# A change to a kernel

A Trainium2 kernel in Tile. Each change is traced through the code before it is run; then its result is given, and at the end why.

## The inputs

From the reference program:

~~~python
D_MODEL = 1024
BATCH = 1
SEQ = 1024
DEPTH = 2
DEC_BATCH = 8
DEC_SEQ = 16
PAST_LEN = 2048
CHUNK = 64
Q_BLOCK = 128
N_MIX_LAYERS = (DEPTH + 1) // 2
N_POOL_LAYERS = DEPTH // 2
A_DK = 128
A_DV = 128
A_HEADS = (D_MODEL // 2) // A_DV
A_W = A_HEADS * A_DK
B_DQK = 64
B_DV = 2 * B_DQK
B_HEADS = (D_MODEL // 2) // B_DV
B_W = B_HEADS * B_DV
IN_COLS = 4 * A_W + 3 * B_W
MIX_W = A_HEADS * A_DV + B_W
POOL_WINDOWS = (2, 4, 8, 16)
POOL_GROUP = D_MODEL // len(POOL_WINDOWS)
POOL_HIST = max(POOL_WINDOWS) - 1
D_FF = 256 * math.ceil(8 * D_MODEL / 3 / 256)
CONV_W = 3
NUM_BUCKETS = 32
MAX_DISTANCE = 128
DN_ALPHA = (2 * DEPTH) ** 0.25
DN_BETA = (8 * DEPTH) ** -0.25
LN_EPS = 1e-5
RMS_EPS = 1e-6
kernel_name = "hgrn2_diffattn_pool_convffn_stream"
_drawn_inputs = setup_inputs
def setup_inputs(seed: int = 0) -> dict:
    key = jax.random.key(seed)
    ks = jax.random.split(key, 24)
    nrm = lambda k, shape, s: jax.random.normal(k, shape, jnp.float32) * s
    return {
        "x_prompt": nrm(ks[0], (BATCH, SEQ, D_MODEL), 1.0),
        "x_sample": nrm(ks[1], (DEC_BATCH, DEC_SEQ, D_MODEL), 1.0),
        "cache_k": nrm(ks[2], (N_MIX_LAYERS, DEC_BATCH, PAST_LEN, B_HEADS, 2 * B_DQK), 1.0),
        "cache_v": nrm(ks[3], (N_MIX_LAYERS, DEC_BATCH, PAST_LEN, B_HEADS, B_DV), 1.0),
        "state_hgrn": nrm(ks[4], (N_MIX_LAYERS, DEC_BATCH, A_HEADS, A_DK, A_DV), 0.5),
        "state_pool": nrm(ks[5], (N_POOL_LAYERS, DEC_BATCH, POOL_HIST, D_MODEL), 1.0),
        "state_ffn_conv": nrm(ks[6], (DEPTH, DEC_BATCH, CONV_W - 1, D_FF), 1.0),
        "w_in_ab": nrm(ks[7], (N_MIX_LAYERS, D_MODEL, IN_COLS), D_MODEL ** -0.5),
        "w_out_ab": nrm(ks[8], (N_MIX_LAYERS, MIX_W, D_MODEL), DN_BETA * MIX_W ** -0.5),
        "lb_logits": nrm(ks[9], (N_MIX_LAYERS, A_W), 0.5),
        "hgrn_norm_g": 1.0 + nrm(ks[10], (N_MIX_LAYERS, A_W), 0.02),
        "diff_lambda": nrm(ks[11], (N_MIX_LAYERS, 4, B_DQK), 0.1),
        "diff_norm_g": 1.0 + nrm(ks[12], (N_MIX_LAYERS, B_DV), 0.02),
        "rel_bias": nrm(ks[13], (NUM_BUCKETS, B_HEADS), 0.2),
        "pool_w": nrm(ks[14], (N_POOL_LAYERS, len(POOL_WINDOWS), POOL_GROUP, POOL_GROUP), DN_BETA * POOL_GROUP ** -0.5),
        "pool_scale": 1.0 + nrm(ks[15], (N_POOL_LAYERS, D_MODEL), 0.02),
        "ffn_w_up": nrm(ks[16], (DEPTH, D_MODEL, 2 * D_FF), D_MODEL ** -0.5),
        "ffn_conv_w": nrm(ks[17], (DEPTH, CONV_W, D_FF), CONV_W ** -0.5),
        "ffn_conv_b": nrm(ks[18], (DEPTH, D_FF), 0.01),
        "ffn_w_down": nrm(ks[19], (DEPTH, D_FF, D_MODEL), DN_BETA * D_FF ** -0.5),
        "ln1_g": 1.0 + nrm(ks[20], (DEPTH, D_MODEL), 0.02),
        "ln1_b": nrm(ks[21], (DEPTH, D_MODEL), 0.01),
        "ln2_g": 1.0 + nrm(ks[22], (DEPTH, D_MODEL), 0.02),
        "ln2_b": nrm(ks[23], (DEPTH, D_MODEL), 0.01),
    }
def setup_inputs(seed=0):
    import zlib
    import numpy as np
    out = dict(_drawn_inputs(seed))
    spreads = {}
    factors = {'hgrn_norm_g': 8.0,
     'diff_norm_g': 8.0,
     'pool_scale': 8.0,
     'ffn_conv_b': 8.0,
     'ln1_b': 3.829,
     'ln2_b': 4.102}
    for name, (base, spread) in spreads.items():
        noise = np.random.default_rng([zlib.crc32(name.encode()), seed]).standard_normal(out[name].shape)
        drawn = base * np.exp(spread * noise) if base else spread * noise
        out[name] = __import__('jax').numpy.asarray(drawn.astype(out[name].dtype))
    for name, factor in factors.items():
        out[name] = (out[name] * factor).astype(out[name].dtype)
    return out
~~~

## The kernel

This version passes the check below. Parts that the changes do not touch are left out, as marked.

~~~python
import math
from contextlib import ExitStack
import numpy as np
import concourse.bass as bass
import concourse.tile as tile
from concourse import mybir
from concourse._compat import with_exitstack
F32 = mybir.dt.float32
F32R = mybir.dt.float32r
BF16 = mybir.dt.bfloat16
U8 = mybir.dt.uint8
AF = mybir.ActivationFunctionType
# ... lines 13 to 16 left out
D = 1024
SEQ = 1024
NS = 8
TS = 16
NTOK = SEQ + NS * TS
NT = NTOK // 128
NPT = SEQ // 128
KD = D // 128
FF = 2816
NF = FF // 128
PAST = 2048
H = 4
DQ = 64
ALPHA = 4.0 ** 0.25
LAM_INIT = 0.8 - 0.6 * math.exp(0.0)
LN_EPS = 1e-5
RMS_EPS = 1e-6
WINDOWS = (2, 4, 8, 16)
HIST = 15
NEG = -1e30
CHUNKS = ((0, 384), (384, 384), (768, 384))
# ... lines 38 to 43 stand in the diff
R1, R2, S3, R3, S4, R4, R5 = 1.523, 1.7, 5, 1.924, 6, 0.553, 1.669
def rel_bucket(rel):
    base = np.where(rel > 0, 16, 0)
    n = np.abs(rel)
    nf = np.maximum(n, 1).astype(np.float32)
    large = 8 + (np.log(nf / np.float32(8)) / np.float32(math.log(16.0)) * np.float32(8)).astype(np.int32)
    large = np.minimum(large, 15)
    return base + np.where(n < 8, n, large)
def shape_constants():
    c = {}
    c["ident"] = np.eye(128, dtype=np.float32)
# ... lines 55 to 89 left out
        same = s // 16 == t // 16
# ... lines 91 to 98 left out
def hybrid_stream_kernel(ctx: ExitStack, tc: tile.TileContext, i, o, k):
# ... lines 100 to 105 left out
    dr = ctx.enter_context(tc.tile_pool(name="dr", bufs=1, space=DRAM))
    wp = pool_of(ctx, "w", 4)
# ... lines 108 to 115 left out
    def x_parts(stack):
        xp = pool_of(stack, "xp", 1, side="right")
        return [xp.tile([128, KD, NTOK], F32R, name=n) for n in ("xh", "xl")]
    x1_s = ctx.enter_context(ExitStack())
    xh, xl = x_parts(x1_s)
    def bank(shape, name):
        return ps.tile(shape, F32, tag="b", name=name)
    def mm(out, a, b, start, stop):
        nc.tensor.matmul(out, a, b, start=start, stop=stop, skip_group_check=True)
    def mm3(out, ah, al, bh, bl, first, last):
        mm(out, ah, bh, first, False)
        mm(out, ah, bl, False, False)
        mm(out, al, bh, False, last)
    def tr(out, in_, n=128):
        nc.tensor.matmul(out, in_, ident[:n, :n], is_transpose=True)
    def split(hi, lo, src, sub=None):
        nc.scalar.copy(hi, src)
        (sub or nc.vector).tensor_tensor(lo, src, hi, ALU.subtract)
    def raw_tile(name="raw"):
        return wp.tile([128, 1024], F32, tag="raw", name=name, bufs=3)
    def split_half(src, sub=None):
        hi = wp.tile([128, 512], F32R, tag="wh", name="hi", bufs=8)
        lo = wp.tile([128, 512], F32R, tag="wl", name="lo", bufs=8)
        split(hi, lo, src, sub or nc.gpsimd)
        return hi, lo
    def load_blocks(src, n, sub=None):
        raw = raw_tile()
        nc.sync.dma_start(raw.rearrange("p (a b) -> p a b", a=src.shape[1]), src)
        return split_blocks(raw, n, sub)
    def split_blocks(raw, n, sub=None):
        hs, ls = [], []
        w = 1024 // n
        for c in range(2):
            hi, lo = split_half(raw[:, 512 * c:512 * c + 512], sub)
            hs += [hi[:, a:a + w] for a in range(0, 512, w)]
            ls += [lo[:, a:a + w] for a in range(0, 512, w)]
        return hs, ls
    def load_cols(w, c0, sub=None):
        hs, ls = [], []
        for q in range(2):
            h, lo = load_blocks(w[:, 4 * q:4 * q + 4, c0:c0 + 256], 4, sub)
            hs += h
            ls += lo
# ... lines 159 to 161 left out
    def load_up(l, c0, sub=None):
        return load_blocks(up_cols(l, c0), 8, sub)
    def load_dn(l, f):
        return load_blocks(i["ffn_w_down"][l, f * 128:(f + 1) * 128, :].unsqueeze(1), 2)
    def to_xt(src, t0):
        for j in range(0, KD, 4):
            p = bank([128, 4, 128], "pxt")
            for q in range(4):
                tr(p[:, q, :], src[:, (j + q) * 128:(j + q + 1) * 128])
            split(xh[:, j:j + 4, t0:t0 + 128], xl[:, j:j + 4, t0:t0 + 128], p)
# ... lines 172 to 175 left out
    def rms_scale(ss, n):
        nc.scalar.activation(ss, ss, AF.Sqrt, scale=1.0 / n, bias=eps[:ss.shape[0], 1:2])
# ... lines 178 to 194 left out
    def store_rows():
        while rows_due:
            nc.sync.dma_start(*rows_due.pop(0))
    def ln_apply():
        while ln_due:
            ln_due.pop(0)()
    def layer_norm_last(lnp, acc_t, sums, g_bc, b_bc, out):
        st = lnp.tile([128, 4], F32, tag="lnst", name="st", bufs=3)
        xg = raw_tile("xg")
# ... lines 204 to 208 left out
        for j in range(2):
            cs = slice(512 * j, 512 * j + 512)
            nc.vector.scalar_tensor_tensor(acc_t[:, cs], xg[:, cs], st[:, 2:3], b_bc[:, cs], ALU.mult, ALU.add)
            nc.sync.dma_start(out[:, cs], acc_t[:, cs])
    def add_res(acc_t, cs, p, sum_col, alpha=ALPHA):
        nc.vector.scalar_tensor_tensor(acc_t[:, cs], acc_t[:, cs], alpha, p, ALU.mult, ALU.add, accum_out=sum_col)
    def bcast(pool, src, tag, name, bufs=1):
        t = pool.tile([128, D], F32, tag=tag, name=name, bufs=bufs)
        nc.sync.dma_start(t, src.partition_broadcast(128))
        return t
    def drain(g):
        for _ in g:
            pass
    def chain(*gens):
        for g in gens:
            yield from g
    def weave(main, side, per_step, skip=0):
        due = 0.0
        for n, _ in enumerate(main):
            if n >= skip:
                due += per_step
            while due >= 1.0:
                due -= 1.0
                next(side, None)
    fm_scr = dr.tile([NT, 128, 3, H, 128], F32, name="fm_scr")
# ... lines 234 to 239 left out
    t4_scr = [dr.tile([4, 2, 128, NTOK // 2], F32, name=f"t4_scr{l}") for l in range(2)]
# ... lines 241 to 243 left out
    def tm_unit(w, t, out):
        a = t * 128
        for kk in range(KD):
            mm3(out, xh[:, kk, a:a + 128], xl[:, kk, a:a + 128], w[0][kk], w[1][kk], kk == 0, kk == KD - 1)
            if kk == 3:
                yield
    def tm_group(st, name, c0, j, along=None, sub=None):
        w = load_cols(w_in, c0 + 256 * j, sub)
        cs = slice(256 * j, 256 * j + 256)
        for t0 in range(0, NT, 3):
            sg = st.tile([128, 3, 256], F32, tag="sg", name="sg")
            for tt in range(3):
                p = bank([128, 256], "ptm")
                for _ in tm_unit(w, t0 + tt, p):
# ... lines 258 to 265 left out
            if name == "ag":
                nc.scalar.activation(sg, sg, AF.Silu)
                nc.gpsimd.tensor_tensor(sg, sg, ga[:, cs].unsqueeze(1).to_broadcast([128, 3, 256]), ALU.mult)
            nc.sync.dma_start(
                tm_scr[name][j][t0 * 128:(t0 + 3) * 128, :].rearrange("(t p) c -> p t c", p=128), sg)
            if name in ("bk", "bv"):
                op, os_ = (o["k_p"], o["k_s"]) if name == "bk" else (o["v_p"], o["v_s"])
                m = min(3, NPT - t0)
                nc.sync.dma_start(
                    op[0, 0].rearrange("(t p) h c -> p t (h c)", p=128)[:, t0:t0 + m, cs], sg[:, 0:m, :])
                if m < 3:
                    nc.sync.dma_start(os_[0].rearrange("b q h c -> (b q) (h c)")[:, cs], sg[:, 2, :])
# ... lines 278 to 290 left out
    def fm_group(st, c0, which):
        wh, wl = load_cols(w_in, c0)
        for j in range(2):
            h = (c0 % 512) // 128 + j
            c = slice(j * 128, j * 128 + 128)
            z = st.tile([128, NTOK], F32, tag="fs", name="z", bufs=1)
            for (a, n) in CHUNKS:
                p = bank([128, n], "pfm")
                for kk in range(KD):
                    mm3(p, wh[kk][:, c], wl[kk][:, c], xh[:, kk, a:a + n], xl[:, kk, a:a + n],
                        kk == 0, kk == KD - 1)
                    if kk in (2, 5):
# ... lines 303 to 321 left out
    def setup_table(sa):
# ... lines 323 to 326 left out
        pt = bank([H, 384], "pt")
# ... lines 328 to 331 left out
    def setup_bias_loads(sa, pa):
# ... lines 333 to 336 left out
        for h in range(H):
            src = t_scr[h:h + 1, 0:256]
            nc.scalar.dma_start(hk[:, h, :], bass.AP(src.tensor, src.offset, [[1, 128], [1, 256]]))
            src = t_scr[h:h + 1, 112:272]
            for c in range(2):
                r0 = 32 * h + 16 * c
                nc.scalar.dma_start(hs[r0:r0 + 16, :], bass.AP(src.tensor, src.offset, [[1, 16], [1, 144]]))
        return flips, hk, hs
    def setup_bias(bias, flips, hk, hs):
        for h in range(H):
            pb = bank([128, 256], "pb")
# ... lines 348 to 350 left out
        pb = bank([128, 144], "pb")
        mm(pb, flips[:, 1, :], hs, True, True)
        nc.vector.tensor_copy(sbias, pb)
    def setup_lambda(ac):
        r = raw_tile("lam")
# ... lines 356 to 365 left out
        pl = bank([128, 1], "pl")
# ... lines 367 to 373 left out
    def setup_conv(l):
        r = raw_tile("r")
        for q, c0 in enumerate(range(0, FF, 1024)):
            n = min(1024, FF - c0)
            a, cs = 32 * q, slice(c0, c0 + n)
            nc.scalar.dma_start(r[a:a + 16, 0:n], i["state_ffn_conv"][l].rearrange("b j f -> (b j) f")[:, cs])
            nc.scalar.dma_start(r[a + 16:a + 19, 0:n], i["ffn_conv_w"][l][:, cs])
            nc.scalar.dma_start(r[a + 19:a + 20, 0:n], i["ffn_conv_b"][l:l + 1, cs])
        yield
        for q, c0 in enumerate(range(0, FF, 1024)):
            a, m = 32 * q, min(8, (FF - c0) // 128)
            pp = bank([128, m, 20], "pp")
# ... lines 386 to 390 left out
    def heads_prompt(sa, pa, bias, nlam, gb):
        head = {}
        live = {}
        def dup(n, h, g):
            assert (n, h // 2) in done
            dst = pa.tile([128, 4, 2, 2, DQ], F32, tag="dup", name="dup", bufs=2)
            hcs = slice((h % 2) * 128, (h % 2) * 128 + 128)
            src = tm_scr[n][h // 2][g * 512:(g + 1) * 512, hcs].rearrange("(t p) (c d) -> p t c d", p=128, c=2)
            for r in range(2):
                for c in range(2):
                    nc.sync.dma_start(dst[:, :, c, r, :], src[:, :, c, :])
            return dst
        def prep(h, g):
            if g == 0:
                hcs = slice((h % 2) * 128, (h % 2) * 128 + 128)
# ... lines 406 to 413 left out
            _, kh, kl, qs, _, _ = head[h]
            cols = slice(g * 512, (g + 1) * 512)
            kdup = dup("bk", h, g)
            qdup = dup("bq", h, g)
            for c in range(2):
                p = bank([128, 4, 128], "pkt")
                for t in range(4):
                    tr(p[:, t, :], kdup[:, t, c].rearrange("p r d -> p (r d)"))
                split(kh[:, c, cols], kl[:, c, cols], p.rearrange("p t c -> p (t c)"))
                p = bank([128, 4, 128], "pqt")
# ... lines 424 to 430 left out
        def scores(h, t):
            _, kh, kl, qs, _, _ = head[h]
            n = (t + 1) * 128
            parts = [(c0, min(512, n - c0)) for c0 in range(0, n, 512)]
            lsum = sa.tile([128, 2, 2], F32, tag="lsum", name="lsum")
            pr = []
            for c in range(2):
# ... lines 438 to 440 left out
                for j, (c0, w) in enumerate(parts):
                    s = bank([128, w], "s")
# ... lines 443 to 451 left out
                if len(parts) == 2:
# ... lines 453 to 455 left out
                for j, (c0, w) in enumerate(parts):
# ... lines 457 to 460 left out
            if len(parts) == 2:
# ... lines 462 to 467 left out
            A = pr[0]
            nc.vector.scalar_tensor_tensor(A[:, 0:n], pr[1][:, 0:n], f, A[:, 0:n], ALU.mult, ALU.add)
            live[h, t] = [A, rl]
        def transposes(h, t):
            A = live[h, t][0]
            ats = []
            for s0 in range(0, t + 1, 4):
                m = min(4, t + 1 - s0)
                p = bank([128, 4, 128], "pat")
                for j in range(m):
                    tr(p[:, j, :], A[:, (s0 + j) * 128:(s0 + j + 1) * 128])
                at = sa.tile([128, 4, 128], F32, tag="at", name="at", bufs=4)
# ... lines 480 to 482 left out
        def values(h, t):
            vt, _, _, _, ob, ssb = head[h]
            _, rl, ats = live.pop((h, t))
            po = bank([128, 128], "po")
# ... lines 487 to 676 left out
    def load_first_block():
        parts = [raw_tile("fm0").rearrange("p (w h t) -> p w h t", w=2, h=H) for _ in range(2)]
# ... lines 679 to 681 left out
    def hgrn(hg, hc, fm0, v0, before_last):
        masks = hc.tile([128, 8, 128], U8, name="masks")
        mraw = raw_tile()
# ... lines 685 to 691 left out
        def begin(bi):
            if bi == NPT:
                fm, v = fm0, v0
            else:
                fm = hg.tile([128, 3, H, 128], F32, tag="fm", name="fm", bufs=3)
                v = hg.tile([128, H, 128], F32, tag="v", name="v", bufs=3)
                load_block(bi, fm, v)
                fm = [fm[:, w] for w in range(3)]
            sf = hg.tile([128, H, 128], F32, tag="sf", name="sf", bufs=3)
            sc = hg.tile([128, H, 128], F32, tag="sc", name="sc", bufs=3)
            nc.gpsimd.memset(sc, 0.0)
            blk[bi] = dict(q=fm[0], P=fm[1], k=fm[2], v=v, sf=sf, sc=sc)
        def level_prep(bi, mi):
            B = blk[bi]
            q, P, kf, sf = B["q"], B["P"], B["k"], B["sf"]
# ... lines 707 to 725 left out
            B["qk", mi] = qk
        def put(bi, mi):
            B = blk[bi]
            mask = masks[:, mi:mi + 1, :].to_broadcast([128, H, 128])
            if mi == 7:
                p = bank([128, H, 128], "psc")
                for h in range(H):
                    mm(p[:, h, :], B["k"][:, h, :], B["q"][:, h, :], True, True)
                nc.vector.copy_predicated(B["sc"], mask, p)
                return
            m = LEVELS[mi]
            def second(x):
                return x.rearrange("p h (b two j) -> p h b two j", two=2, j=m)[:, :, :, 1, :]
            qk = B["qk", mi]
            p = bank([128, H, 64], "psc")
            if m < 32:
                for h in range(H):
                    mm(p[:, h, :].rearrange("p (b j) -> p b j", j=m), qk[:, h, :], second(qk)[:, h], True, True)
                nc.vector.copy_predicated(second(B["sc"]), second(mask), p.rearrange("p h (b j) -> p h b j", j=m))
            else:
                for b in range(64 // m):
                    r = slice(2 * m * b, 2 * m * b + m)
                    for h in range(H):
                        mm(p[r, h, m * b:m * b + m], qk[:, h, r], qk[:, h, 2 * m * b + m:2 * m * b + 2 * m], True, True)
                for b in range(64 // m):
                    r = slice(2 * m * b, 2 * m * b + m)
                    nc.scalar.copy(B["sc"][r, :, 2 * m * b + m:2 * m * b + 2 * m], p[r, :, m * b:m * b + m])
        def edge_prep(bi):
            B = blk[bi]
            qb = hg.tile([128, H, 128], F32, tag="qb", name="qb")
            kb = hg.tile([128, H, 128], F32, tag="kb", name="kb")
            nc.scalar.activation(qb, B["P"], AF.Exp)
            nc.scalar.activation(kb, B["sf"], AF.Exp)
# ... lines 759 to 763 left out
            nc.vector.tensor_tensor(kb, kb, B["k"], ALU.mult)
            nc.vector.tensor_tensor(qb, qb, B["q"], ALU.mult)
            B.update(qb=qb, kb=kb, fl=fl)
        def edge_tr(bi):
            B = blk[bi]
            pk = bank([128, H, 128], "pk")
            for h in range(H):
                tr(pk[:, h, :], B["kb"][:, h, :])
            kt = hg.tile([128, H, 128], F32, tag="kt", name="kt")
            nc.scalar.copy(kt, pk)
            B["kt"] = kt
# ... lines 775 to 780 left out
        def outputs(bi):
            B = blk.pop(bi)
            po = bank([128, H, 128], "po")
            for h in range(H):
                mm(po[:, h, :], B["sc"][:, h, :], B["v"][:, h, :], True, False)
                mm(po[:, h, :], B["qb"][:, h, :], S[:, h, :], False, True)
            pS = bank([128, H, 128], "pS")
            for h in range(H):
                mm(pS[:, h, :], B["kt"][:, h, :], B["v"][:, h, :], True, True)
            for h in range(H):
                nc.vector.scalar_tensor_tensor(S[:, h, :], S[:, h, :], B["fl"][:, h, 0:1], pS[:, h, :],
# ... lines 792 to 795 left out
        def outputs_streams(bi):
            B = blk.pop(bi)
            po = bank([128, H, 128], "po")
            for h in range(H):
                mm(po[:, h, :], B["sc"][:, h, :], B["v"][:, h, :], True, False)
                qe = hg.tile([128, 2, 4, 2, 16], F32, tag="qe", name="qe")
                nc.gpsimd.memset(qe, 0.0)
                qv = B["qb"][:, h, :].rearrange("p (j two q) -> p j two q", two=2, q=16)
                nc.vector.tensor_copy(qe[:, 0, :, 0, :], qv[:, :, 0, :])
                nc.vector.tensor_copy(qe[:, 1, :, 1, :], qv[:, :, 1, :])
                for half in range(2):
# ... lines 807 to 816 left out
                    (nc.gpsimd if half else nc.vector).tensor_tensor(vb, B["v"][:, h:h + 1, :].to_broadcast([128, 4, 128]),
                                            vmask[:, b0:b0 + 4].unsqueeze(2).to_broadcast([128, 4, 128]), ALU.mult)
                    pS = bank([128, 4, 128], "pS")
                    mm(pS, B["kt"][:, h, :], vb, True, True)
                    for b in range(4):
                        nc.vector.scalar_tensor_tensor(s0[:, b, :], s0[:, b, :], B["fl"][:, h, b0 + b:b0 + b + 1],
# ... lines 823 to 830 left out
        for n in range(len(work) + LAG + 1):
            if n < len(work):
                bi, w = work[n]
                if w == 0:
                    begin(bi)
# ... lines 836 to 856 left out
    st = pool_of(x1_s, "st_tm", 3, side="right")
# ... lines 858 to 863 left out
    ssa = per.tile([128, NT, H], F32, name="ssa")
    with ExitStack() as pr_s:
        pa = pool_of(pr_s, "pa", 1)
        sa = pool_of(pr_s, "sa", 2)
        bias = pa.tile([128, H, 256], F32, name="bias")
        setup = {}
        def bring_x(t):
# ... lines 871 to 874 left out
            to_xt(xt, t * 128)
        def first_steps(t):
            if t + 1 < NT:
# ... lines 878 to 888 left out
        def second_steps(t):
            if t == 2:
                setup_bias(bias, *setup["bias"])
            if t in (4, 6):
                setup[t] = setup_conv((t - 4) // 2)
                next(setup[t])
            if t in (6, 8):
                next(setup[t - 2])
        bring_x(0)
        drain(chain(tm_group(st, "bq", 2048, 0, first_steps, nc.vector), tm_group(st, "bk", 2560, 0, second_steps),
                    tm_group(st, "bv", 3072, 0)))
        nlam, coef = setup["lam"]
        side = heads_prompt(sa, pa, bias, nlam, gb)
        weave(chain(tm_group(st, "bq", 2048, 1), tm_group(st, "bk", 2560, 1), tm_group(st, "bv", 3072, 1)),
              side, R1)
        weave(chain(tm_group(st, "ai", 1024, 0), tm_group(st, "ai", 1024, 1), tm_group(st, "ag", 1536, 0)),
              side, R2)
        new = load_new()
        drain(side)
# ... lines 908 to 911 left out
    next(running)
    with ExitStack() as fm_s:
        stf = pool_of(fm_s, "st_fm", 1)
        weave(chain(fm_group(stf, 0, "q"), fm_group(stf, 512, "f"), fm_group(stf, 256, "q"),
# ... lines 916 to 930 left out
    def early_heads():
        w0.extend(load_cols(w_out, 0, nc.vector))
        gates = raw_tile("gates").rearrange("p (t h c) -> p t h c", t=2, h=H)
        for t in range(2):
            ot = raw_tile("ot").rearrange("p (h c) -> p h c", h=8)
            load_heads(t, ot)
            early[t] = ot, gate(t, gates[:, t])
    with ExitStack() as hg_s:
        hc = pool_of(hg_s, "hc", 1, side="right")
        hg = pool_of(hg_s, "hg", 2, side="right")
        for _ in range(S4):
            next(running)
        weave(hgrn(hg, hc, *first_block, early_heads), running, R4)
    more_act.clear()
    xh, xl = x_parts(ctx)
    cst = pool_of(ctx, "cst", 1, side="right").tile([128, NF, 18], F32, name="cst")
    acc_s = []
    def open_acc():
        acc_s.append(ExitStack())
        accp = pool_of(acc_s[0], "accp", 1)
        return [accp.tile([128, D], F32, name=f"acc{t}") for t in range(NT)]
    def load_acc(tiles, rows):
        for t in range(NT):
            nc.sync.dma_start(tiles[t], rows(t))
    def close_acc():
        acc_s.pop().close()
    def scr_rows(l, t):
        return x_scr[l][t * 128:(t + 1) * 128, :]
    with ExitStack() as ph:
        so = pool_of(ph, "so", 2, side="right")
        rms_scale(ssa.rearrange("p t h -> p (t h)"), 128)
        def fetch(t):
            if t not in early:
                ot = so.tile([128, 8, 128], F32, tag="ot", name="ot", bufs=3)
                load_heads(t, ot)
                early[t] = ot, gate(t, so.tile([128, H, 128], F32, tag="gate", name="gt"))
        def heads_norm(t):
            ot, gt = early.pop(t)
# ... lines 969 to 972 left out
        y0 = [raw_tile("y0").rearrange("p (t c) -> p t c", c=256) for _ in range(2)]
        w1 = []
        def first_columns():
            ots = {}
            for t in range(NPT + 3):
                if t == 4:
                    w1.append(load_cols(w_out, 256))
                if t < NPT:
                    fetch(t)
# ... lines 982 to 984 left out
                if 2 <= t < NPT + 2:
                    to_xt(ots.pop(t - 2), (t - 2) * 128)
                    yield
                if t >= 3:
                    p = bank([128, 256], "po")
                    for _ in tm_unit(w0, t - 3, p):
# ... lines 991 to 995 left out
        drain(running)
        at_s.close()
        acc = open_acc()
        load_acc(acc, x_rows)
        sp = pool_of(ph, "sp", 2, side="right")
        sums = sp.tile([128, NT, 4], F32, name="sums", bufs=1)
        def out_unit(w, t, j):
            p = bank([128, 256], "po")
            drain(tm_unit(w, t, p))
            add_res(acc[t], slice(256 * j, 256 * j + 256), p, sums[:, t, j:j + 1])
# ... lines 1006 to 1009 left out
        for t in range(NT):
            if t == 4:
                to_xt(last_ot, NPT * 128)
# ... lines 1013 to 1016 left out
            if t < NPT:
                add_res(acc[t], slice(0, 256), y0[t // 4][:, t % 4, :], sums[:, t, 0:1])
        w3 = load_cols(w_out, 768)
        g_bc = bcast(sp, i["ln1_g"][0], "g", "g_bc")
        b_bc = bcast(sp, i["ln1_b"][0], "bb", "b_bc")
        for t in range(3):
            out_unit(w2, t, 2)
        for t in range(NT):
            if t + 3 < NT:
                out_unit(w2, t + 3, 2)
            if t + 3 == NT - 1:
                first = [load_up(0, 0, nc.vector), load_up(0, FF, nc.vector)]
            ln_apply()
# ... lines 1030 to 1037 stand in the diff
             ("s1", "t1", 0, False), ("b1", "t4", 1, False), ("s4", "x11", 0, False))
    AHEAD = 5
    def ffn_up(l, acc, late, first, leave):
        ua_s = ExitStack()
        ua = pool_of(ua_s, "ua", 2, side="right")
        open_f = {}
        def begin(f):
            ext = ua.tile([128, 2 + SEQ + NS * 18], F32, tag="ext", name="ext")
            bb = ua.tile([128, NTOK], F32, tag="bb", name="bb")
            exs = ext[:, 2 + SEQ:].rearrange("p (b q) -> p b q", q=18)
            nc.vector.memset(ext[:, 0:2], 0.0)
            nc.vector.tensor_copy(exs[:, :, 0:2], prm[l][:, f, 0:16].rearrange("p (b j) -> p b j", j=2))
            open_f[f] = ext, exs, bb
            return ext, exs, bb
        def put_a(f, a, p, n):
            ext, exs, _ = open_f[f]
            m = max(0, min(n, SEQ - a))
            nc.scalar.copy(ext[:, 2 + a:2 + a + m], p[:, 0:m])
            if m < n:
                nc.scalar.copy(exs[:, :, 2:18], p[:, m:n].rearrange("p (b q) -> p b q", q=16))
        def conv(f):
            ext, exs, bb = open_f.pop(f)
            cw = [prm[l][:, f, 16 + j:17 + j] for j in range(4)]
            cv = ua.tile([128, NTOK], F32, tag="cv", name="cv", bufs=1)
            parts = [(cv[:, 0:SEQ], [ext[:, j:j + SEQ] for j in range(3)]),
                     (cv[:, SEQ:].rearrange("p (b q) -> p b q", q=16), [exs[:, :, j:j + 16] for j in range(3)])]
            for dst, tap in parts:
                nc.scalar.activation(dst, tap[0], AF.Identity, scale=cw[0], bias=cw[3])
            for dst, tap in parts:
                for j in (1, 2):
                    nc.vector.scalar_tensor_tensor(dst, tap[j], cw[j], dst, ALU.mult, ALU.add)
            yield
            nc.scalar.activation(cv, cv, AF.Silu)
            nc.gpsimd.tensor_copy(cst[:, f, 0:2], ext[:, SEQ:SEQ + 2])
            nc.gpsimd.tensor_copy(cst[:, f, 2:18].rearrange("p (b j) -> p b j", j=2), exs[:, :, 16:18])
            nc.vector.tensor_tensor(cv, cv, bb, ALU.mult)
# ... lines 1074 to 1105 stand in the diff
        tmp_s = ExitStack()
        tmp = pool_of(tmp_s, "tmp", 1)
        tt = {n: [tp.tile([128, 4, HALF], F32R, name=f"{n}{hl}") for hl in "hl"] for n in ("t1", "t2", "t3")}
        h0, h1 = slice(0, HALF), slice(HALF, NTOK)
        def temp(n):
            return tmp.tile([128, HALF], F32, tag=n, name=n)
        def combine(kk):
            A, B, C = temp("sa"), temp("sb"), temp("sc")
            nc.vector.tensor_tensor(A, xh[:, kk, h0], xl[:, kk, h0], ALU.add)
            nc.gpsimd.tensor_tensor(B, xh[:, kk, h1], xl[:, kk, h1], ALU.add)
            nc.gpsimd.tensor_tensor(C, xh[:, 4 + kk, h1], xl[:, 4 + kk, h1], ALU.add)
            nc.vector.tensor_tensor(A, B, A, ALU.subtract)
            nc.vector.tensor_tensor(B, C, B, ALU.subtract)
            nc.vector.tensor_tensor(C, C, A, ALU.subtract)
            yield
            for n, src in (("t3", B), ("t1", A), ("t2", C)):
                split(tt[n][0][:, kk], tt[n][1][:, kk], src)
            yield
            A, B = temp("sa"), temp("sb")
            nc.gpsimd.tensor_tensor(A, xh[:, 4 + kk, h0], xl[:, 4 + kk, h0], ALU.add)
            nc.vector.tensor_tensor(B, A, C, ALU.subtract)
            parts = [raw_tile("t4") for _ in range(2)]
            split(*[r[:, 0:HALF].bitcast(F32R) for r in parts], B)
            yield
            for n in range(2):
                nc.sync.dma_start(t4_scr[l][kk, n], parts[n][:, 0:HALF])
        def swap():
            for n, x in enumerate((xh, xl)):
                nc.sync.dma_start(x[:, 0:4, h1].bitcast(F32), t4_scr[l][:, n].rearrange("k p t -> p k t"))
        def tokens(n, q, c):
            cs = slice(c * (HALF // 2), (c + 1) * (HALF // 2))
            if n[0] == "t" and n != "t4":
                return [x[:, q, cs] for x in tt[n]]
            k0, side = {"x00": (0, 0), "x10": (4, 0), "x11": (4, 1), "t4": (0, 1)}[n]
            a = side * HALF + cs.start
            return [x[:, k0 + q, a:a + HALF // 2] for x in (xh, xl)]
        raws, wts = {}, {}
        def fetch(f, part):
            raw = raw_tile()
            nc.sync.dma_start(raw.rearrange("p (k c) -> p k c", c=128), up_cols(l, part * FF + f * 128))
            raws[f, part] = raw
        sums = {}
        def prepare(n):
            f, m = PLAIN + n // 7, n % 7
            if f >= NF:
                return
            name = SEVEN[m][0]
            a, b = raws[f, 0], raws[f, 1]
            up, lo = slice(0, 512), slice(512, 1024)
            if m == 1:
                sums[1] = temp("sa")[:, 0:512]
                sums[2] = temp("sb")[:, 0:512]
                nc.vector.tensor_tensor(sums[1], b[:, up], b[:, lo], ALU.add)
                nc.vector.tensor_tensor(sums[2], sums[1], a[:, up], ALU.subtract)
                nc.vector.tensor_tensor(b[:, up], a[:, up], b[:, up], ALU.subtract)
            if name == "s4":
                nc.vector.tensor_tensor(a[:, lo], a[:, lo], sums[2], ALU.subtract)
# ... lines 1163 to 1192 stand in the diff
        side = conv(PLAIN - 1)
        H2 = HALF // 2
        for n in range(n_last + 1):
            f, m = PLAIN + n // 7, n % 7
# ... lines 1197 to 1202 stand in the diff
                fetch(f + 2, 0)
            _, tok, bi, starts = SEVEN[m]
            ext, _, bb = open_f[f]
            wh, wl = wts.pop(n)
            for c in range(2):
                if starts:
                    banks[bi, c] = bank([128, H2], "pu")
                p = banks[bi, c]
                for q in range(4):
                    th, tl = tokens(tok, q, c)
                    mm3(p, wh[:, q], wl[:, q], th, tl, starts and q == 0, q == 3)
                a0, a1 = c * H2, HALF + c * H2
                e0, b0, b1 = ext[:, 2 + a0:2 + a0 + H2], bb[:, a0:a0 + H2], bb[:, a1:a1 + H2]
# ... lines 1216 to 1227 left out
                else:
                    put_a(f, a1, p, H2)
# ... lines 1230 to 1233 left out
            if m in (0, 1, 2, 3, 4):
                next(side, None)
            if m == 6:
                drain(side)
                side = conv(f)
        drain(side)
        ua_s.close()
    GROUPS = [(2 * n, 2 * n + 1) for n in range(9)] + [(18,), (19, 20, 21)]
    def ffn_down(l, last, ahead):
        d_s = ExitStack()
        acc = open_acc()
        cp = pool_of(d_s, f"fc{l}", 2)
        gpools = [pool_of(d_s, f"ga{l}", 2)]
        def fetch(f):
            w = load_dn(l, f)
            g = cp.tile([128, NTOK], F32, tag="graw", name="graw", bufs=1)
            nc.sync.dma_start(g, g_scr[l][f])
            gp = gpools[(f // 2) % 2]
            gh = gp.tile([128, NTOK], F32R, tag="gh", name="gh")
            gl = gp.tile([128, NTOK], F32R, tag="gl", name="gl")
            split(gh, gl, g)
            return f, w, gh, gl
        def down(fs, tiles=range(NT), finish=None):
            for t in tiles:
                ts = slice(t * 128, t * 128 + 128)
                sums = cp.tile([128, 2], F32, tag="sums", name="sums")
                for j in range(2):
                    cs = slice(512 * j, 512 * j + 512)
                    p = bank([128, 512], "pd")
                    if j:
                        ln_apply()
                    for n, (_, w, gh, gl) in enumerate(fs):
                        mm3(p, gh[:, ts], gl[:, ts], w[0][j], w[1][j], n == 0, n == len(fs) - 1)
                    if fs[0][0] == 0:
                        nc.vector.scalar_tensor_tensor(acc[t][:, cs], acc[t][:, cs], ALPHA, p, ALU.mult, ALU.add)
                    elif finish is None:
                        nc.vector.tensor_tensor(acc[t][:, cs], acc[t][:, cs], p, ALU.add)
                    else:
                        add_res(acc[t], cs, p, sums[:, j:j + 1], 1.0)
# ... lines 1273 to 1275 left out
        ready = [fetch(f) for f in GROUPS[0]]
        load_acc(acc, lambda t: scr_rows(l, t))
        yield acc
        gpools.append(pool_of(d_s, f"gb{l}", 2, side="right"))
        cq = pool_of(d_s, f"fd{l}", 1, side="right")
        for n, group in enumerate(GROUPS[:-1]):
            nxt, todo = [], list(GROUPS[n + 1])
            for t, _ in enumerate(down(ready)):
                if t in (1, 4, 6) and todo:
                    nxt.append(fetch(todo.pop(0)))
# ... lines 1286 to 1291 left out
        b_bc = raw_tile("b_bc")
        nc.sync.dma_start(b_bc, i["ln2_b"][l].partition_broadcast(128))
        def finish(t, sums):
            if not last:
                layer_norm(cp, acc[t], sums, g_bc, b_bc)
                if t >= LATE:
                    to_xt(acc[t - LATE], (t - LATE) * 128)
                return
            y = o["y_p"][0, t * 128:(t + 1) * 128, :] if t < NPT else o["y_s"].rearrange("b q d -> (b q) d")
            if t in FAST:
                ln_apply()
                layer_norm_last(cp, acc[t], sums, g_bc, b_bc, y)
            else:
                layer_norm(cp, acc[t], sums, g_bc, b_bc)
                ln_due.append(lambda: nc.sync.dma_start(y, acc[t]))
        if last:
            drain(down(tail, range(NT), finish))
        else:
            drain(down(tail[:1], range(NT - 3, NT)))
            drain(down(tail, range(NT - 3), finish))
            ahead()
            drain(down(tail[1:], range(NT - 3, NT), finish))
# ... lines 1314 to 1317 left out
    def conv_state(l, n, pool):
        c0 = 512 * n
        if c0 >= FF:
            return
        m = min(512, FF - c0)
        p = bank([18, 512], "pc")
# ... lines 1324 to 1329 left out
    def conv_ffn(l, last, acc, late, first, ahead=None):
        down = ffn_down(l, last, ahead)
        got = []
        ffn_up(l, acc, late, first, lambda: got.append(next(down)))
        drain(down)
        return got[0]
    def load_bands(pool, j0, n):
        band = pool.tile([128, n, 4, 128], F32R, name=f"band{j0}")
        for j in range(0, n, 2):
            m = min(2, n - j)
            raw = raw_tile()
# ... lines 1341 to 1343 left out
    def load_pool_weights():
        sc_bc = raw_tile("sc_bc")
        nc.sync.dma_start(sc_bc, i["pool_scale"][0].partition_broadcast(128))
        ws = []
        for gp in range(2):
            raw = raw_tile()
# ... lines 1350 to 1359 left out
    def pool_mixer(acc, late, ws):
        with ExitStack() as ph:
# ... lines 1362 to 1365 left out
            b_bc = raw_tile("b_bc")
# ... lines 1367 to 1369 left out
            hh = pw.tile([128, KD, 120], F32R, name="hh")
            hl = pw.tile([128, KD, 120], F32R, name="hl")
            def bring_history():
                hist = raw_tile("hist")
                nc.sync.dma_start(hist[0:120, :], i["state_pool"][0].rearrange("b j d -> (b j) d"))
                for j in range(0, KD, 4):
                    p = bank([128, 4, 120], "ph")
                    for q in range(4):
                        tr(p[:, q, :], hist[0:120, (j + q) * 128:(j + q + 1) * 128], 120)
                    split(hh[:, j:j + 4], hl[:, j:j + 4], p)
            def project(fh, fl, n):
                uh = sp.tile([n, D], F32R, tag="uh", name="uh", bufs=3)
                ul = sp.tile([n, D], F32R, tag="ul", name="ul", bufs=3)
                for j in range(2):
                    p = bank([n, 2, 256], "pu")
                    for gg in range(2):
                        g = 2 * j + gg
                        for kk in range(2):
                            f = 2 * g + kk
                            mm3(p[:, gg, :], fh[:, f, :], fl[:, f, :], ws[g][0][kk], ws[g][1][kk], kk == 0, kk == 1)
                    cs = slice(512 * j, 512 * j + 512)
                    split(uh[:, cs], ul[:, cs], p.rearrange("p g c -> p (g c)"))
                return uh, ul
            def windows(t, terms):
                sums = sp.tile([128, 4], F32, tag="sums", name="sums")
                if t == 0:
                    nc.scalar.mul(acc[t], acc[t], ALPHA)
                for j in range(2):
                    p = bank([128, 2, 256], "py")
                    for gg in range(2):
                        g = 2 * j + gg
                        cs = slice(256 * g, 256 * g + 256)
                        n = 0
                        for bm, us in terms:
                            for u in us:
                                mm(p[:, gg, :], bm[:, g, :], u[:, cs], n == 0, n == 2 * len(terms) - 1)
                                n += 1
                        if t == 0:
                            nc.vector.scalar_tensor_tensor(acc[t][:, cs], p[:, gg, :], rc[:, g:g + 1], acc[t][:, cs],
                                                           ALU.mult, ALU.add, accum_out=sums[:, g:g + 1])
                    if t:
                        add_res(acc[t], slice(512 * j, 512 * j + 512), p.rearrange("p g c -> p (g c)"),
# ... lines 1412 to 1414 left out
                layer_norm(sp, acc[t], sums, g_bc, b_bc, nc.gpsimd if t in PG else None, scr_rows(1, t))
            us = {}
            for n in range(NT + 1):
# ... lines 1418 to 1420 left out
                if n == 6:
                    first = [load_up(1, 0, nc.vector), load_up(1, FF, nc.vector)]
                if n == NPT:
                    us[n] = project(hh, hl, 120)
                else:
                    a = min(n, NPT) * 128
                    us[n] = project(xh[:, :, a:a + 128], xl[:, :, a:a + 128], 128)
                ln_apply()
                if n == 0:
                    nc.sync.dma_start(o["pool_p"][0, 0], acc[NPT - 1][128 - HIST:128, :])
                    for b in range(NS):
                        nc.sync.dma_start(o["pool_s"][0, b], acc[NT - 1][16 * b + 1:16 * b + 16, :])
                if late and n < 3:
                    t = late.pop(0)
                    to_xt(acc[t], t * 128)
                if n == 1:
# ... lines 1437 to 1452 stand in the diff
        "ln1_g", "ln1_b", "ln2_g", "ln2_b"]
_OUTS = [("y_p", (1, 1024, 1024)), ("y_s", (8, 16, 1024)),
         ("k_p", (1, 1, 1024, 4, 128)), ("v_p", (1, 1, 1024, 4, 128)), ("hgrn_p", (1, 1, 4, 128, 128)),
         ("pool_p", (1, 1, 15, 1024)), ("conv_p", (2, 1, 2, 2816)),
         ("k_s", (1, 8, 16, 4, 128)), ("v_s", (1, 8, 16, 4, 128)), ("hgrn_s", (1, 8, 4, 128, 128)),
         ("pool_s", (1, 8, 15, 1024)), ("conv_s", (2, 8, 2, 2816))]
def kernel(**inputs):
    import concourse.bacc as bacc
    from concourse.bass_utils import run_bass_kernel_spmd
    nc = bacc.Bacc("TRN2", target_bir_lowering=False, num_devices=1)
    arrays, ins, consts, outs = {}, {}, {}, {}
    for name in _INS:
        a = np.ascontiguousarray(inputs[name])
        arrays[f"in_{name}"] = a
        ins[name] = nc.dram_tensor(f"in_{name}", a.shape, mybir.dt.from_np(a.dtype), kind="ExternalInput").ap()
    for name, a in shape_constants().items():
        a = np.ascontiguousarray(a)
        arrays[f"const_{name}"] = a
        consts[name] = nc.dram_tensor(f"const_{name}", a.shape, mybir.dt.from_np(a.dtype), kind="ExternalInput").ap()
    for name, shape in _OUTS:
        outs[name] = nc.dram_tensor(f"out_{name}", shape, F32, kind="ExternalOutput").ap()
# ... lines 1474 to 1476 left out
    return tuple(r.results[0][f"out_{name}"] for name, _ in _OUTS)
~~~

## The check

Each version is built for the chip and then run in the instruction-level simulator with its race detector on. The run must end, and the outputs must be finite and agree with the reference within bounds. A version can fail by a data race, a semaphore race, a deadlock, NaN or inf, wrong values, a read of memory that it has not written, or a refusal by the build. The simulator fills memory that was never written with NaN and refuses most reads of bytes that still belong to an earlier tile. Tile gives a tile its slot at its first write; tiles of one tag take their slots in the order in which the code first writes them, while other ready work may be reordered; a deadlock over slots is found when the kernel is built. The race detector takes semaphore waits and drains, with what follows from them, as order. Queue order serves between TensorE's matmuls and transposes, except in the row-tile case below; on another engine it does not order a compute instruction's write after an earlier compute instruction's read, whatever the distance. It also counts as data races, when nothing orders them, two engines on one PSUM bank and 32-partition quadrant, reads included; two matmuls from different row tiles of one tiling mode into one bank and quadrant; and two Pool instructions in which different Q7 cores both read or both write the same 16 partitions, the cores being counted from each operand's start partition. A wait on an engine's compute instruction covers its earlier compute instructions. Most reads of SBUF or PSUM bytes last written under another tensor's name are refused, padding included.

## Change 1, to the kernel above

~~~diff
--- before.py
+++ after.py
@@ -38,6 +38,7 @@
 LEVELS = (1, 2, 4, 8, 16, 32, 64)
 LAST = 3
 LATE = 3
+LATE_UP = 6
 FAST = (6, 7, 8)
 PG = (1, 2, 8)
 OG = (4, 5, 7)
@@ -1030,8 +1031,8 @@
             out_unit(w3, t, 3)
             nc.vector.tensor_tensor(sums[:, t, 0:2], sums[:, t, 0:2], sums[:, t, 2:4], ALU.add)
             layer_norm(sp, acc[t], sums[:, t], g_bc, b_bc, nc.gpsimd if t in OG else None, scr_rows(0, t))
-            if t >= LATE:
-                to_xt(acc[t - LATE], (t - LATE) * 128)
+            if t >= LATE_UP:
+                to_xt(acc[t - LATE_UP], (t - LATE_UP) * 128)
     HALF = NTOK // 2
     PLAIN = 3
     SEVEN = (("a0", "x00", 0, True), ("s3", "t3", 1, True), ("s2", "t2", 0, False), ("a1", "x10", 2, True),
@@ -1074,32 +1075,35 @@
             yield
             yield
             nc.sync.dma_start(g_scr[l][f], cv)
-        def plain(f, w, order):
-            _, _, bb = begin(f)
-            for part, c in order:
-                a, n = CHUNKS[c]
-                p = bank([128, n], "pu")
-                for kk in range(KD):
-                    mm3(p, w[part][0][kk], w[part][1][kk], xh[:, kk, a:a + n], xl[:, kk, a:a + n],
-                        kk == 0, kk == KD - 1)
-                if part == 0:
-                    put_a(f, a, p, n)
-                else:
-                    nc.vector.tensor_copy(bb[:, a:a + n], p)
-                yield
-        u = plain(0, first, [(0, 0), (0, 1), (1, 0), (1, 1), (0, 2), (1, 2)])
-        for s in range(6):
-            next(u)
-            if s == 0:
-                ln_apply()
-            if s == 1:
+        def plain(f, w, part, c):
+            a, n = CHUNKS[c]
+            p = bank([128, n], "pu")
+            for kk in range(KD):
+                mm3(p, w[part][0][kk], w[part][1][kk], xh[:, kk, a:a + n], xl[:, kk, a:a + n],
+                    kk == 0, kk == KD - 1)
+            if part == 0:
+                put_a(f, a, p, n)
+            else:
+                nc.vector.tensor_copy(open_f[f][2][:, a:a + n], p)
+        begin(0)
+        begin(1)
+        for c in range(3):
+            for f, part in ((0, 0), (0, 1), (1, 0), (1, 1)):
+                if c == 0 and f == 1 and part == 0:
+                    second = [load_up(l, 128), load_up(l, FF + 128)]
+                plain(f, second if f else first, part, c)
+                if c == 0:
+                    ln_apply()
+                if c < 2 and (f, part) != (0, 0) and late:
+                    t = late.pop(0)
+                    to_xt(acc[t], t * 128)
+                if c == 2 and f:
+                    next(cv)
+            if c == 0:
                 store_rows()
-            if s in (1, 2, 3) and late:
-                t = late.pop(0)
-                to_xt(acc[t], t * 128)
-            if s == 3:
-                second = [load_up(l, 128), load_up(l, FF + 128)]
-        drain(u)
+            if c == 1:
+                cv = conv(0)
+        third = [load_up(l, 256), load_up(l, FF + 256)]
         close_acc()
         tt_s = ExitStack()
         tp = pool_of(tt_s, "tt", 1)
@@ -1163,30 +1167,25 @@
             src = {"a0": a[:, up], "a1": a[:, lo], "b1": b[:, lo], "s1": sums.get(1), "s2": sums.get(2),
                    "s3": b[:, up], "s4": a[:, lo]}[name]
             wts[n] = [x.rearrange("p (k c) -> p k c", c=128) for x in split_half(src)]
-        both = [(p, c) for p in range(2) for c in range(3)]
         side = chain(*[combine(kk) for kk in range(4)])
-        third = []
-        for f, w in ((1, second), (2, third)):
-            u = plain(f, w, both)
-            cv = conv(f - 1)
-            for s in range(6):
-                next(u)
-                if s in (0, 2):
-                    next(cv, None)
-                if f == 1 and s == 4:
-                    third += [load_up(l, 256), load_up(l, FF + 256)]
-                if f == 2 and s in (1, 2):
-                    fetch(PLAIN, s - 1)
-                if f == 2 and s >= 4:
-                    prepare(s - 4)
-                for _ in range(2 if f == 1 else 1):
-                    next(side, None)
-            drain(u)
-            drain(cv)
+        for _ in range(2):
+            next(side)
+        cv = chain(cv, conv(1))
+        begin(2)
+        for s in range(6):
+            plain(2, third, s // 3, s % 3)
+            for _ in range(2 if s < 4 else 1):
+                next(cv, None)
+            if s in (0, 1):
+                fetch(PLAIN, s)
+            if s >= 3:
+                prepare(s - 3)
+            for _ in range(3):
+                next(side, None)
         drain(side)
-        swap()
+        drain(cv)
         fetch(PLAIN + 1, 0)
-        for n in range(2, AHEAD):
+        for n in range(3, AHEAD):
             prepare(n)
         banks = {}
         n_last = 7 * (NF - PLAIN) - 1
@@ -1197,6 +1196,8 @@
             if m == 0:
                 begin(f)
             prepare(n + AHEAD)
+            if n == 2:
+                swap()
             if m == 0 and f + 1 < NF:
                 fetch(f + 1, 1)
             if m == 2 and f + 2 < NF:
@@ -1437,16 +1438,16 @@
                     windows(0, [(band[:, 0], us[0])])
                 elif 1 < n <= NPT:
                     windows(n - 1, [(band[:, 1], us[n - 1]), (band[:, 2], us[n - 2])])
-                if n > LATE:
-                    to_xt(acc[n - 1 - LATE], (n - 1 - LATE) * 128)
+                if n > LATE_UP:
+                    to_xt(acc[n - 1 - LATE_UP], (n - 1 - LATE_UP) * 128)
             windows(NPT, [(band_s[:, 0], us[NT]), (band_s[0:120, 1], us[NPT])])
         return first
     got = {}
     def ahead_weights():
         got["ws"] = load_pool_weights()
-    acc = conv_ffn(0, False, acc, list(range(NT - LATE, NT)), first, ahead_weights)
+    acc = conv_ffn(0, False, acc, list(range(NT - LATE_UP, NT)), first, ahead_weights)
     first = pool_mixer(acc, list(range(NT - LATE, NT)), got["ws"])
-    conv_ffn(1, True, acc, list(range(NT - LATE, NT)), first)
+    conv_ffn(1, True, acc, list(range(NT - LATE_UP, NT)), first)
 _INS = ["x_prompt", "x_sample", "cache_k", "cache_v", "state_hgrn", "state_pool", "state_ffn_conv",
         "w_in_ab", "w_out_ab", "lb_logits", "hgrn_norm_g", "diff_lambda", "diff_norm_g", "rel_bias",
         "pool_w", "pool_scale", "ffn_w_up", "ffn_conv_w", "ffn_conv_b", "ffn_w_down",
~~~

### Trace

1. The diff in order.
 - `LATE_UP = 6` is a new Python constant.
 - The first layer-norm loop calls `to_xt` six tiles late and touches xh/xl, tag "b" banks and `acc`.
 - `plain` becomes one call per (f, part, c), and blocks 0 and 1 interleave over three chunks. Touched: ext, bb, wh/wl, raw and xh/xl.
 - `third` is now loaded before `close_acc()`.
 - The middle section is rewritten: `side` (the four `combine`s), `cv`, `fetch` and `prepare` share six steps of `plain(2, ...)`. Touched: raw, "sa"/"sb"/"sc", wh/wl and `t4_scr`.
 - `swap()` moves to n == 2 of the main loop.
 - The pool mixer's `to_xt` and both `conv_ffn` late lists use `LATE_UP`.

2. Are all x columns written before they are read? NT = 9, and the norm loop transposes t-6 = 0, 1, 2, which are tokens 0..383, chunk 0 exactly. The late list is 3..8. At c = 0 the three steps other than (0,0) pop 3, 4, 5 (tokens 384..767, chunk 1). At c = 1 they pop 6, 7, 8 (768..1151, chunk 2). Each pop is emitted before the `plain` that reads it, and xh/xl are tracked tiles, so the reads wait. A normalisation still pending in `ln_due` is run by `ln_apply()` after the (0,0) step, ahead of the first pop.

3. Pool mixer: `if n > LATE_UP` fires for n = 7, 8, 9 and writes tiles 0, 1, 2. `project` read token columns 0..383 at n = 0, 1, 2, so the overwrite follows its readers. `finish` keeps LATE, covering 0..5, and the mixer's own late list is still 6, 7, 8. The two sets meet exactly.

4. ext and bb have two slots (`ua` has bufs 2). The tiles made by `begin(0)` and `begin(1)` take both, each at its first write. The tiles made by `begin(2)` need block 0's slots, whose readers end in `conv(0)`. Two `next(cv)` calls at c == 2 carry conv(0) through its taps, its Silu, the copies to `cst` and the multiply by `bb`, all emitted before `begin(2)`. The slots come free with no later code.

5. wh/wl have 8 slots. `load_up` makes two hi tiles, so `first` holds 4 and `second` holds 4. `third` needs 4 more, and `first` is last read by the c = 2 plains of block 0, already emitted. No cycle arises.

6. Can swap be late? It overwrites `x[:, 0:4, h1]`. Token names on that area: only "t4", used by "b1" at m = 5. "x11" reads k 4..7. Combine and `plain(2)` reads are all emitted before the main loop, and n = 2 precedes n = 5. Correct data order.

7. Now the raw tag, `bufs=3`. `side` needs counting. Each `combine` has three yields, and its DMA to `t4_scr` runs on the next call after the third yield. For combine kk (0-based) the pair of "t4" raw tiles is therefore written on `next` number 3kk+3, and its DMA comes on number 3kk+4.
 - Before the loop: calls 1 and 2 (kk = 0 differences, then splits).
 - s = 0: `fetch(PLAIN, 0)` takes a raw tile. Then call 3 writes kk 0's pair, call 4 issues its DMAs and kk 1's differences, call 5 makes kk 1's splits.
 - s = 1: `fetch(PLAIN, 1)` takes a raw tile. Then call 6 writes kk 1's pair.

8. How many slots does that leave? The first-write order is: third's two raws, raws[3,0], pair kk 0, raws[3,1], pair kk 1. third's raws and pair kk 0 release by already emitted splits and DMAs. raws[3,0] ("a") is last read by s4 at `prepare(6)`, which runs in the main loop at n = 1. raws[3,1] ("b") is last read by b1 at `prepare(5)`, at n = 0. At call 6 both are live: two of three slots. parts[0] of kk 1 takes the third, and parts[1] has none.

9. Can parts[0] leave first? `split` does `nc.scalar.copy(hi, src)` and then `tensor_tensor(lo, src, hi, ALU.subtract)`. hi is parts[0] and lo is parts[1]. The subtract reads parts[0] and is the first write of parts[1]. So parts[0] is released only after an instruction that cannot run until parts[1] has a slot. It cannot leave first.

10. Could a or b leave first by running `prepare` early, since other ready work may be reordered? `prepare(1)` writes `sums[1] = temp("sa")` and `sums[2] = temp("sb")`, and `tmp` has one slot per tag. sums[2] reads a, and s4 at `prepare(6)` reads sums[2], so a's release hangs on an "sb" slot. The "sb" slot is held by kk 1's B, the source of the stuck subtract. Behind it in first-write order stand kk 2's and kk 3's "sb" tiles, before sums[2]. For b: sums[1] reads b and needs "sa", behind kk 2's A. kk 2's A is finished by `tensor_tensor(A, B, A, ...)` with kk 2's B in "sb", which is blocked too. Neither a nor b can be released.

11. So the circle is closed: parts[1] waits for a raw slot. a and b wait for `prepare`'s sums, those wait for "sb", "sb" waits for the subtract, and the subtract waits for parts[1]. Does the earlier code have the same overlap? It gave two `next` calls per step in the f = 1 pass (12 calls) and the 13th at f = 2, s = 0, and only then fetched at s = 1 and s = 2. Every pair was gone before a long-lived raw arrived. The change removes that spacing: kk 1, kk 2 and kk 3 now land after both fetches.

12. Remaining places: `cv` is bound at c == 1 before its use at c == 2. `cv` has one buffer, and `chain(cv, conv(1))` issues conv(0)'s store before conv(1)'s taps. `next(side)` without a default is called only twice, well short of the 12 yields. Pool sizes do not change, so space does not bring an earlier refusal.

13. Weighing: the x tiling, late lists, swap and conv slots all close. The raw tag does not: at s = 1 of layer 0's `plain(2)` steps, four raw tiles must be live in three slots, and every release depends on the blocked write. It rests on slot order alone, not timing, so it should be met on every schedule and found when the kernel is built. The forecast is a deadlock over slots.

Verdict before the run: it deadlocks (chance of passing: 4 in 100).

### Result

The version deadlocked.

~~~text
DeadlockException: Deadlock detected!
Tile sb_11780 (needed by I-11783, InstTensorTensor from kernel.py::1119) is waiting for a slot of tag 'sb' (without tag= or offset=, a tile's tag is its name) of pool 'tmp' (bufs=1); all of that tag's slots are held by sb_11770.
Tile sa_11822 (needed by I-11824, InstTensorTensor from kernel.py::1129) is waiting for a slot of tag 'sa' (without tag= or offset=, a tile's tag is its name) of pool 'tmp' (bufs=1); all of that tag's slots are held by sa_11779.
Tile sc_11834 (needed by I-11837, InstTensorTensor from kernel.py::1120) is waiting for a slot of tag 'sc' (without tag= or offset=, a tile's tag is its name) of pool 'tmp' (bufs=1); all of that tag's slots are held by sc_11781.
Tile t4_11774 (needed by I-11776, InstTensorTensor from kernel.py::134) is waiting for a slot of tag 'raw' of pool 'w' (bufs=3); all of that tag's slots are held by raw_11710, raw_11767, t4_11773.
Tile ext_12450 (needed by I-12452, InstMemset from kernel.py::1049) is waiting for a slot of tag 'ext' (without tag= or offset=, a tile's tag is its name) of pool 'ua' (bufs=2); all of that tag's slots are held by ext_11962, ext_12207.
If the tiles on a line above must be live at the same time, raise bufs= for their tag or give some of them another tag.
  line 1475, in kernel: with tile.TileContext(nc) as tc:
~~~

## Trying a fix

Steps 8 to 11 found it: t4_11774, kk 1's parts[1], waits for tag 'raw', held by raw_11710, raw_11767 and t4_11773. The sa, sb, sc and ext lines follow from it. Both fetches must come late enough that no t4 pair follows the second.

~~~diff
--- before.py
+++ after.py
@@ -1177,10 +1177,10 @@
             for _ in range(2 if s < 4 else 1):
                 next(cv, None)
-            if s in (0, 1):
-                fetch(PLAIN, s)
+            for _ in range(3):
+                next(side, None)
+            if s in (2, 3):
+                fetch(PLAIN, s - 2)
             if s >= 3:
                 prepare(s - 3)
-            for _ in range(3):
-                next(side, None)
         drain(side)
         drain(cv)
~~~

Calls 3 to 11 now precede the first fetch, at s = 2; calls 12 and 13 follow at s = 3, before the second. The last pair meets one long-lived raw: three slots suffice. prepare(0) still finds both raws, and prepare(1) takes "sa" and "sb" after every combine. third's four weight tiles plus three prepared ones make seven of eight. A race hidden behind the deadlock, perhaps at the later swap, is the remaining risk, judged small. Chance of passing: 85 in 100.

The patched version passed the check.

The patched version passed, so the x tiling, the late lists and the later `swap()` held in this run; it was not run on a chip. The patch cures the fault. It gives up early loading: the second fetch now stands directly before `prepare(0)`, which looks its tile up in `raws`. The instructions of `prepare(0)` read only the first tile; `prepare(1)`, one step later, is the first to read the second. "Both fetches must come late enough" is too strong: by the count, the first could have stayed at s = 0, since one long-lived raw leaves two slots for a pair, and giving the t4 pairs another tag would also end their wait, if space allows.

## Why change 1 failed

The rule comes from the check's text: tiles of one tag are first written in code order, so an earlier tile that cannot leave keeps its slot from a later one, whatever else is ready. In the kernel before the change, the last pair's store was emitted before either long-lived load took a slot. That order, not the slot count alone, kept three slots sufficient.

The trace in hindsight. The forecast was right. Steps 8 to 10 decided it, after step 7's count, which holds when recounted: two calls before the loop, three at s = 0, the sixth at s = 1. The 13-call spacing in step 11 also holds: 12 at f = 1, then one. The message agrees with steps 8 and 9, and its `sb` and `sa` lines bear out step 10, including its second loop through kk 2's tiles. The passes given in steps 2, 3 and 6 to the x tiles, the late lists and `swap` were first run in the patched version, and no second fault showed there.

To carry over. When a change moves long-lived loads earlier among a generator's steps, count the generator's calls by number and list every live tile of the shared tag at each first write. Then check whether what frees those loads waits, through a slot or through data, on the blocked instruction; here it did so through the one-slot tags "sa" and "sb".
